# A change to a kernel

A Trainium2 kernel in raw Bass. Each change is traced through the code before it is run; then its result is given, and at the end why.

## The inputs

From the reference program:

~~~python
D_MODEL = 1024
BATCH = 1
SEQ = 512
DEPTH = 1
DEC_BATCH = 8
DEC_SEQ = 8
PAST_LEN = 1024
PAGE_SIZE = 128
HEAD_DIM = 64
N_Q_HEADS = 8
N_KV_HEADS = 2
GQA_GROUP = N_Q_HEADS // N_KV_HEADS
ATTN_WIDTH = N_Q_HEADS * HEAD_DIM
WINDOW = 128
ATTN_BLOCK = WINDOW
ROPE_THETA = 10000.0
N_GMLP_HEADS = 8
GMLP_HEAD_DIM = 64
GMLP_WIDTH = N_GMLP_HEADS * GMLP_HEAD_DIM
CHUNK = 128
MIX_WIDTH = ATTN_WIDTH + GMLP_WIDTH
Q_END = ATTN_WIDTH
K_END = Q_END + N_KV_HEADS * HEAD_DIM
V_END = K_END + N_KV_HEADS * HEAD_DIM
GU_END = V_END + GMLP_WIDTH
IN_WIDTH = GU_END + GMLP_WIDTH
N_MEM = 256
MEM_HEADS = 4
MEM_HEAD_DIM = 64
MEM_WIDTH = MEM_HEADS * MEM_HEAD_DIM
PEER_HEADS = 8
N_KEYS = 128
N_EXPERTS = N_KEYS * N_KEYS
PEER_TOPK = 16
D_KEY = 256
D_HALF = D_KEY // 2
PEER_BLOCK = 128
EPS = 1e-6
NEG_INF = -1e30
kernel_name = 'hymba_swa_sgu_peer_decode_step'
~~~

The reference program's inputs, by name, type and shape:

~~~text
x_prompt: float32 [1, 512, 1024]
x_sample: float32 [8, 8, 1024]
mem_prompt: float32 [1, 256, 1024]
cache_swa_k: float32 [1, 8, 128, 2, 64]
cache_swa_v: float32 [1, 8, 128, 2, 64]
cache_mem_k: float32 [1, 8, 256, 4, 64]
cache_mem_v: float32 [1, 8, 256, 4, 64]
g_mix: float32 [1, 1024]
w_in: float32 [1, 1024, 1792]
attn_sinks: float32 [1, 8]
g_sgu: float32 [1, 8, 64]
w_spatial: float32 [1, 8, 128, 128]
b_spatial: float32 [1, 8, 128]
g_attn_out: float32 [1, 512]
g_gmlp_out: float32 [1, 512]
w_out: float32 [1, 1024, 1024]
g_cross: float32 [1, 1024]
g_mem: float32 [1, 1024]
w_cq: float32 [1, 1024, 256]
w_mk: float32 [1, 1024, 256]
w_mv: float32 [1, 1024, 256]
w_co: float32 [1, 256, 1024]
g_ffn: float32 [1, 1024]
w_peer_q: float32 [1, 1024, 2048]
peer_sub_keys: float32 [1, 8, 2, 128, 128]
peer_u: float32 [1, 16384, 1024]
peer_v: float32 [1, 16384, 1024]
g_final: float32 [1024]
~~~

## The kernel

This version passes the check below. Parts that the changes do not touch are left out, as marked.

~~~python
from contextlib import ExitStack
import numpy as np
import concourse.bass as bass
from concourse import mybir
F32 = mybir.dt.float32
BF16 = mybir.dt.bfloat16
U32 = mybir.dt.uint32
ALU = mybir.AluOpType
ACT = mybir.ActivationFunctionType
AX_X = mybir.AxisListType.X
P = 128
D = 1024
KD = D // P
TILES = 5
# ... lines 15 to 22 left out
PHEADS, NKEYS, TOPK = 8, 128, 16
EPS = 1e-6
NEG = -1e30
LOWEST = -3.4028235e38
BLOCKS = 4 + 4 * PHEADS
# ... lines 28 to 39 left out
def shape_tables():
# ... lines 41 to 44 left out
    t["band"] = np.where((c[None] > r[:, None]) & (c[None] <= r[:, None] + P), 0.0, NEG)
    t["eps"] = np.full((P, 1), EPS)
    t["iota"] = np.broadcast_to(np.arange(TOPK), (P, TOPK))
# ... lines 48 to 95 left out
def hybrid_step(nc, I, O):
    ctx = ExitStack()
    with ctx:
# ... lines 99 to 106 left out
        band = sb("band", 2 * P)
        eps = sb("eps", 1)
        iota = sb("iota", TOPK)
# ... lines 110 to 117 left out
        ps = ctx.enter_context(nc.psum_tensor("ps", [P, 8 * 512], F32))
        def bank(n, w=512):
            return ps[:, n * 512:n * 512 + w]
        def v3(ap, a):
            return ap.rearrange("p (a b) -> p a b", a=a)
# ... lines 123 to 184 left out
        U_s = v3(R[:, 17408:18432], 4)
# ... lines 186 to 240 left out
        slots.append(x_res[:, 3 * D:5 * D])
        u_rows = [r[:, 0:D] for r in slots]
        v_rows = [r[:, D:ROW] for r in slots]
        mx, nmx, rs, es, rden = (stat[:, 8 * i:8 * i + 8] for i in range(1, 6))
# ... lines 245 to 282 left out
        h_std, h_rows, h_tr, h_T = (sem(n) for n in ("h_std", "h_rows", "h_tr", "h_T"))
        n_std, n_rows, n_tr, n_T = (sem(n) for n in ("n_std", "n_rows", "n_tr", "n_T"))
        p_std, p_rows, p_tr, p_T, p_q, p_qo = (sem(n) for n in ("p_std", "p_rows", "p_tr", "p_T", "p_q", "p_qo"))
        wo_done, x1_out = sem("wo_done"), sem("x1_out")
        qs_out, qs_T, qbd_out, qbd_zero = (sem(n) for n in ("qs_out", "qs_T", "qbd_out", "qbd_zero"))
        x2_out = sem("x2_out")
        mv_moved = sem("mv_moved")
        l_sc, l_max, l_exp, l_pT, l_pTo, l_pv, l_o, l_oT, l_oTo, l_wo, l_add = (
            sem(n) for n in ("l_sc", "l_max", "l_exp", "l_pT", "l_pTo", "l_pv", "l_o", "l_oT", "l_oTo", "l_wo",
                             "l_add"))
        a_qk, a_sc, a_max, a_exp, a_pT, a_pTo, a_pv, a_o = (
            sem(n) for n in ("a_qk", "a_sc", "a_max", "a_exp", "a_pT", "a_pTo", "a_pv", "a_o"))
        o_mm, o_add = sem("o_mm"), sem("o_add")
        f_std, f_tr, f_out = sem("f_std"), sem("f_tr"), sem("f_out")
        xn_ready = sem("xn_ready")
        pq_q, pq_qo, pq_t, pq_to, pq_s, pq_so = (sem(n) for n in ("pq_q", "pq_qo", "pq_t", "pq_to", "pq_s", "pq_so"))
        best_ready, gexp_ready, idx_ready = sem("best_ready"), sem("gexp_ready"), sem("idx_ready")
        landed = [sem(f"landed{i}") for i in range(len(slots))]
        gate_ready = sem("gate_ready")
        u_used, v_used = sem("u_used"), sem("v_used")
        gelu_ready, coef_ready, diag_ready, acc_added = (
            sem(n) for n in ("gelu_ready", "coef_ready", "diag_ready", "acc_added"))
        fin_std, fin_y = sem("fin_std"), sem("fin_y")
        last_sq, last_eps = sem("last_sq"), sem("last_eps")
        block = ctx.enter_context(nc.Block())
        G_MIX, G_MEM, G_MRG, G_CRS = range(4)
        def chain_of(eng, s):
            state = [0]
            def count(ins):
                ins.then_inc(s, 1)
                state[0] += 1
            def hold():
                eng.wait_ge(s, state[0])
            def chain(ins):
                count(ins)
                hold()
            return chain, count, hold
        def tile_of(b):
            return (b + 4) // 8
        def tile_end(t):
            return TOPK * (8 * t + 4)
        def starts_tile(b):
            return b == 0 or b % 8 == 4
        def slot_table():
            last = {}
            for g in range(BLOCKS * TOPK):
                held = max((p for p in SLOT_PHASES if p[0] <= g), key=lambda p: p[0])[1]
                n = min(held, key=lambda i: (last.get(i, -1), held.index(i)))
                last[n] = g
                yield n
        slot_of = list(slot_table())
        def arrivals(g):
            return 16 * slot_of[:g + 1].count(slot_of[g])
        def held_by(g):
            return max((e for e in range(g) if slot_of[e] == slot_of[g]), default=None)
        PREP_AT = {1: -1, 2: 122, 3: 200, 4: 210}
        QUERY_AT = {1: 5, 2: 134, 3: 208, 4: 218}
        CROSS_AT = {1: 8, 2: 138, 3: 222, 4: 244}
# ... lines 341 to 350 stand in the diff
            return (2 * r, 2 * r + 1, 4 + 2 * r, 5 + 2 * r)
        def out_tile(n):
            return 2 + n % 3 if n < 9 else (2, 3, 4)[n - 9]
        def x1_ready(t):
            return 8 + t
        PIECES = ((LO, LO, 0, 0), (HI, HI, 1, 0), (LO, HI, 0, 1), (HI, LO, 1, 1))
        FINAL_SLOT = {18: 0, 19: 1, 21: 2, 29: 3}
        @block.sync
        def _(sp):
            def load(dst, src, s):
                sp.dma_start(dst, src).then_inc(s, 16)
            load(gains[:, :], I["gains"][:, :], ld_gains)
            for i, (a, b) in enumerate(MKV_PARTS):
                k = slice(a, b)
                load(mem_T[:, k], v3(I["memT"][:, :], KD)[:, k], ld_mkv[i])
                load(w_mkv[:, k], v3(I["w_mkv"][:, :], KD)[:, k], ld_mkv[i])
            def load_xT(t):
                src = I["x_sampleT"] if t == 0 else I["x_promptT"][:, (t - 1) * D:t * D]
                load(tile_T(t), v3(src, KD), ld_xT[t])
            def load_win(c):
                a, b = CHUNKS[c]
                load(w_in[c], v3(I["w_in"][:, KD * a:KD * b], KD), ld_win[c])
            def load_wpq(h):
                n = W_ORDER.index(h)
                load(w_pq(h), v3(I["w_pq"][:, n * ROW:(n + 1) * ROW], KD), ld_wpq[h % 4])
            load_xT(1)
            load_win(0)
            load(eps[:, :], I["tab_eps"][:, :], ld_tab)
            load(xr(1), I["x_prompt"][0, 0:P, :], ld_x[1])
            load(rot, v3(I["tab_rot"][:, :], TILES), ld_rot)
            for c in range(1, 4):
                load_win(c)
            load_xT(0)
            flat = I["x_sample"].rearrange("a b d -> (a b) d")
            load(xr(0)[LO], flat, ld_x[0])
            load(xr(0)[HI], flat, ld_x[0])
            load(mem_x, I["mem_prompt"][0].rearrange("(t p) d -> p t d", p=P), ld_mem)
            load(ident[:, :], I["tab_ident"][:, :], ld_late)
            load_xT(2)
            load(xr(2), I["x_prompt"][0, P:2 * P, :], ld_x[2])
            load(vc, I["cache_swa_v"][0].rearrange("b w h d -> w b (h d)"), ld_swa)
            load(smask, v3(I["tab_smask"][:, :], 2), ld_swa)
            for name, dst in (("band", band), ("iota", iota), ("headsel", headsel), ("gather", gather)):
                load(dst[:, :], I["tab_" + name][:, :], ld_late)
            load(wsp, I["w_spT"][:, :, :], ld_gating)
            load(triu, I["tab_triu"][:, :], ld_gating)
            load(blocks, I["tab_blocks"][:, :], ld_gating)
            for c in range(2 * SAMPLES):
                load(w8[c * 8:(c + 1) * 8], I["w_spT"][0:8, :, 0:8], ld_gating)
            for t in range(3, TILES):
                load_xT(t)
                load(xr(t), I["x_prompt"][0, (t - 1) * P:t * P, :], ld_x[t])
            load(fold, I["tab_fold"][:, :], ld_ffn)
            sp.wait_ge(m_std, 1)
            load(kcT, v3(I["swa_kT"][:, :], SAMPLES), ld_swa)
            for name in ("k", "v"):
                sp.dma_start(O[f"swa_{name}_s"][0, :, 0:P - SAMPLE_LEN].rearrange("b w h d -> b (w h d)"),
# ... lines 408 to 439 left out
            load(g_ffn, I["g_ffn"][0:1, :].broadcast_to([P, D]), ld_ffn)
# ... lines 441 to 454 left out
            sp.wait_ge(v_used, max(g for g in range(BLOCKS * TOPK) if slot_of[g] == 9) + 1)
# ... lines 456 to 472 left out
            load(g_fin, I["g_final"].rearrange("(a d) -> a d", a=1).broadcast_to([P, D]), ld_ffn)
# ... lines 474 to 487 left out
        def _(pool):
# ... lines 489 to 491 left out
            small(g_sgu[:, :], I["g_sgu"].rearrange("a h d -> a (h d)").broadcast_to([P, 512]))
            small(sinks[:, :], I["attn_sinks"][0:1, :].broadcast_to([P, HEADS]))
            pool.wait_ge(w_masked, 1)
            pool.memset(q_bd, 0.0).then_inc(qbd_zero, 1)
            for b in range(BLOCKS):
                pool.wait_ge(idx_ready, b + 1)
                for k in range(TOPK):
                    g = b * TOPK + k
                    if held_by(g) is not None:
                        pool.wait_ge(v_used, held_by(g) + 1)
                    elif slot_of[g] == 0:
                        pool.wait_ge(h_tr, TILES - 1)
                        pool.wait_ge(stored, 16 * 4)
                    elif slot_of[g] in (1, 2):
                        pool.wait_ge(wo_done, 2)
                    elif slot_of[g] in (3, 4):
                        pool.wait_ge(wo_done, 3)
                    elif slot_of[g] == 9:
                        pool.wait_ge(x_std, TILES)
                    elif slot_of[g] == 5:
                        pool.wait_ge(p_q, 2)
                    elif slot_of[g] == 7:
                        pool.wait_ge(l_wo, 2)
                    elif slot_of[g] == 6:
                        pool.wait_ge(p_q, TILES)
                    elif slot_of[g] == 8:
# ... lines 518 to 522 left out
        def _(act):
# ... lines 524 to 666 left out
                act.wait_ge(pq_s, s + 1)
                if s > 0:
                    act.wait_ge(best_ready, s)
                act.activation(ss, v3(bank(5)[:, 256:512], 2), ACT.Copy).then_inc(pq_so, 1)
            def gates(s, m):
                act.wait_ge(best_ready, s + 1)
                act.activation(gate[:, m, :], bestv, ACT.Exp, bias=negtop, accum_out=esum).then_inc(gexp_ready, 1)
            queries_out(0)
            queriesT_out(0)
            scores_out(0)
            act.wait_ge(gvn_out, TILES)
            act.activation(mv_l, mv, ACT.Copy).then_inc(mv_moved, 1)
            gates(0, 0)
            def prep(t, step):
                if step == 0:
                    act.wait_ge(*((x1_out, 2) if t == 1 else (o_add, x1_ready(t))))
                    if t == 2:
                        act.wait_ge(u_used, 4 * TOPK)
                    if t == 3:
                        act.wait_ge(l_pv, t)
                    if t == 4:
                        act.wait_ge(p_tr, t + 1)
                    to = xn(1) if t == 1 else xn(0) if t == 2 else U_s.rearrange("p a b -> p (a b)")
                    row_norm(t, to, p_std, ss_c)
                elif step == 3:
                    act.wait_ge(p_q, t + 1)
                    act.activation(qcT(t), v3(bank(0 if t == 2 else 2)[:, 0:256], 2), ACT.Copy).then_inc(p_qo, 1)
            act.wait_ge(sgu_out, TILES)
            prep(1, 0)
            queries_out(1)
            queriesT_out(1)
            scores_out(1)
            def ffn(t, part):
                if part == 0:
                    act.wait_ge(l_add, 2 * t)
                    if t >= 2:
                        act.wait_ge(u_used, tile_end(t - 2))
                    row_norm(t, xn(t), f_std, ss_f)
                elif part in (5, 8):
                    h = (part - 5) // 3
                    act.wait_ge(f_tr, 2 * t + h)
                    act.activation(expert_T(t)[:, 4 * h:4 * h + 4, :], v3(bank(6), 4), ACT.Copy).then_inc(f_out, 1)
            def cross(t, step):
                if step == 4:
                    act.wait_ge(l_max, t + 1)
                    for i in range(MHEADS):
                        src = (BOTH if i < 2 else NEXT)[:, i % 2, :]
                        ins = act.activation(U_s[:, i, :], src, ACT.Exp, bias=nmx[:, i:i + 1], scale=0.125,
                                             accum_out=rs[:, i:i + 1])
                    ins.then_inc(l_exp, 1)
                elif step == 8:
                    act.wait_ge(l_pT, t + 1)
                    act.activation(U_p[:, 0:4, :], v3(bank(7), 4), ACT.Copy).then_inc(l_pTo, 1)
                    act.activation(U_p[:, 4:8, :], v3(bank(6), 4), ACT.Copy)\
                       .then_inc(l_pTo, 1)
                elif step == 15:
# ... lines 723 to 729 stand in the diff
                                       accum_out=rs[:, 4 + i:5 + i])
                    act.activation(es[:, 4:8], es[:, 4:8], ACT.Exp).then_inc(a_exp, 1)
                elif step == 8:
                    act.wait_ge(a_pT, u + 1)
                    act.wait_ge(*((a_pv, u) if u > 0 else (l_pv, 2)))
                    act.activation(U_p[:, 0:4, :], v3(bank(7), 4), ACT.Copy).then_inc(a_pTo, 1)
                    act.activation(U_p[:, 4:8, :], v3(bank(6), 4), ACT.Copy)\
                       .then_inc(a_pTo, 1)
                elif step == 13 and r == 1:
                    act.wait_ge(a_o, 2 * (t - 1))
                    chain(act.activation(U_p[:, 0:4, :], v3(OU, 4), ACT.Square, accum_out=ss_a[:, t:t + 1]))
                    act.activation(ss_a[:, t:t + 1], ss_a[:, t:t + 1], ACT.Sqrt, bias=eps[:, 0:1], scale=1.0 / 512)\
                       .then_inc(n_std, 1)
            def diagonal(b, k):
                g = b * TOPK + k
                col = slice(k, k + 1)
                act.wait_ge(u_used, g + 1)
                act.activation(hgelu[:, b % 2, col], hdot[:, b % 2, col], ACT.Gelu).then_inc(gelu_ready, 1)
                if k == 0:
                    act.wait_ge(gate_ready, b + 1)
                act.wait_ge(gelu_ready, g + 1)
                act.activation(coef[:, b % 2, col], gate[:, b % 4, col], ACT.Copy, scale=hgelu[:, b % 2, col])\
                   .then_inc(coef_ready, 1)
                if g >= DIAGS:
                    act.wait_ge(v_used, g - DIAGS + 1)
                act.wait_ge(coef_ready, g + 1)
                act.activation(diag[:, g % DIAGS, :], fold[:, 0:HALF], ACT.Copy, scale=coef[:, b % 2, col])\
                   .then_inc(diag_ready, 1)
            def final(t):
                act.wait_ge(acc_added, t + 1)
                spare = expert_T(1 if t == 3 else 2)
                chain(act.activation(spare, v3(xr(t), KD), ACT.Square, accum_out=stat[:, 64 + t:65 + t]))
                act.activation(stat[:, 64 + t:65 + t], stat[:, 64 + t:65 + t], ACT.Sqrt, bias=eps[:, 0:1],
                               scale=1.0 / D).then_inc(fin_std, 1)
            act.wait_ge(ld_ffn, 32)
            for b in range(BLOCKS):
                for k in range(TOPK):
                    g = b * TOPK + k
                    for n, step in query_steps(g):
                        if step == 9 and n > 1:
                            queries_out(n)
                        if step == 11 and n > 1:
                            queriesT_out(n)
                        if step == 13 and n > 1:
                            scores_out(n)
                        if step == 21:
                            gates(n, n % 4)
                    if k == 9 and b in FINAL_SLOT:
                        final(FINAL_SLOT[b])
                    diagonal(b, k)
                    for t, at in CROSS_AT.items():
                        cross(t, g - at)
                    for t, r, u, at in units():
                        unit(t, r, u, g - at)
                    for t in PREP_AT:
                        if g == PREP_AT[t]:
# ... lines 786 to 801 left out
        def _(dve):
            chain, _, _ = chain_of(dve, chain_v)
            def gains_of(g, a, b, w):
                return gains[:, g * KD + a:g * KD + b].unsqueeze(2).broadcast_to([P, b - a, w])
            def sample_sinks():
# ... lines 807 to 812 left out
                chain(dve.tensor_reduce(sinks_s[:, :], v3(tmp[:, 0:8], 2), AX_X, ALU.add))
            def mask_gating():
                dve.wait_ge(ld_gating, 16 * 19)
                dve.wait_ge(x_std, 3)
                dve.tensor_tensor(wsp, wsp, triu.unsqueeze(1).broadcast_to([P, HEADS, P]), ALU.mult)
                for h in range(HEADS):
                    ins = dve.tensor_tensor(w_smp[:, h, :].rearrange("p (b r) -> p b r", b=16),
                                            blocks.rearrange("p (b r) -> p b r", b=16),
                                            w8[:, h, :].unsqueeze(1).broadcast_to([P, 16, 8]), ALU.mult)
# ... lines 822 to 829 left out
            def rope(src, dst, t, n):
# ... lines 831 to 834 left out
                def ang(a, b, heads):
                    return rot[rows, t, a:b].unsqueeze(1).broadcast_to([nr, heads, b - a])
                dve.tensor_tensor(t3[:, :, 0:half], r3[:, :, half:HD], ang(HD, HD + half, n), ALU.mult)
                dve.tensor_tensor(t3[:, :, half:HD], r3[:, :, 0:half], ang(HD + half, 2 * HD, n), ALU.mult)
                if n == HEADS:
# ... lines 840 to 843 left out
                    for j in range(2):
                        ins = dve.tensor_tensor(o[:, j], o[:, j], t3[:, 4 * j:4 * j + 4], ALU.add)
                else:
                    o = dst[rows].rearrange("p (h d) -> p h d", d=HD)
                    chain(dve.tensor_tensor(o, r3, ang(0, HD, n), ALU.mult))
                    ins = dve.tensor_tensor(o, o, t3, ALU.add)
# ... lines 850 to 873 left out
            def gating_squares(t):
# ... lines 875 to 878 left out
                dve.tensor_reduce(gv_ss[r], t3[r], AX_X, ALU.add).then_inc(gv_ssq, 1)
                dve.wait_ge(gv_ssq, t + 1)
            def gating_values(t):
# ... lines 882 to 885 left out
                chain(dve.tensor_tensor(gv, gv, gv_r[r].unsqueeze(2).broadcast_to([r.stop - r.start, HEADS, HD]),
# ... lines 887 to 889 left out
            def gated(t):
# ... lines 891 to 893 left out
                chain(dve.tensor_tensor(t3[r], v3(bank(4 if t == 0 else 6)[r], HEADS),
                                        bias[r].unsqueeze(2).broadcast_to([r.stop - r.start, HEADS, HD]), ALU.add))
# ... lines 896 to 938 left out
            for j in range(4):
                ins = dve.scalar_tensor_tensor(s_smp[:, j, :], bank(5 + j // 2)[:, (j % 2) * 192:(j % 2) * 192 + 192],
                                               0.125, smask[:, j % 2, :], ALU.mult, ALU.add)
            chain(ins)
            chain(dve.tensor_reduce(mx[:, 0:4], s_smp, AX_X, ALU.max))
            for kv in range(KV):
                ins = dve.tensor_tensor(mx[:, 2 * kv:2 * kv + 2], mx[:, 2 * kv:2 * kv + 2],
                                        sinks_s[:, kv:kv + 1].broadcast_to([P, 2]), ALU.max)
            chain(ins)
            chain(dve.tensor_scalar(nmx[:, 0:4], mx[:, 0:4], -1.0, None, ALU.mult))
            for kv in range(KV):
                ins = dve.tensor_tensor(es[:, 2 * kv:2 * kv + 2], nmx[:, 2 * kv:2 * kv + 2],
                                        sinks_s[:, kv:kv + 1].broadcast_to([P, 2]), ALU.add)
# ... lines 952 to 954 left out
            chain(dve.tensor_tensor(rs[:, 0:4], rs[:, 0:4], es[:, 0:4], ALU.add))
            chain(dve.reciprocal(rden[:, 0:4], rs[:, 0:4]))
            chain(dve.tensor_tensor(spread.rearrange("p (j h) -> p j h", h=4),
                                    rden[:, 0:4].unsqueeze(2).broadcast_to([P, 4, 4]),
                                    headsel[:, :].unsqueeze(1).broadcast_to([P, 4, 4]), ALU.mult))
# ... lines 960 to 966 left out
            dve.tensor_tensor(o_exp.rearrange("p j (h d) -> p j h d", d=HD),
                              v3(bank(6)[:, 0:256], 4).unsqueeze(2).broadcast_to([P, 4, 4, HD]),
                              spread.rearrange("p (j h) -> p j h", h=4).unsqueeze(3).broadcast_to([P, 4, 4, HD]),
# ... lines 970 to 988 left out
            def add_halves(done, out):
                dve.wait_ge(done, 1)
                for c, rows in enumerate((LO, HI)):
                    to = xr(0)[LO, c * 512:(c + 1) * 512]
                    ins = dve.tensor_tensor(to, to, bank(7)[rows], ALU.add)
# ... lines 994 to 1011 left out
            chain(dve.tensor_reduce(mx_c, v3(bank(7), 2), AX_X, ALU.max))
# ... lines 1013 to 1018 left out
            chain(dve.scalar_tensor_tensor(s_one, v3(ps[:, 0:1024], HEADS), 0.125,
                                           band[:, P:2 * P].unsqueeze(1).broadcast_to([P, HEADS, P]), ALU.mult, ALU.add))
            chain(dve.tensor_reduce(mx, s_one, AX_X, ALU.max))
            chain(dve.tensor_tensor(mx, mx, sinks[:, :], ALU.max))
            chain(dve.tensor_scalar(nmx, mx, -1.0, None, ALU.mult))
            dve.tensor_tensor(es, nmx, sinks[:, :], ALU.add).then_inc(sc_max, 1)
            dve.wait_ge(l_exp, 1)
            chain(dve.reciprocal(rden_c, sum_c))
            chain(dve.tensor_tensor(spread[:, 0:8].rearrange("p (g h) -> p g h", h=4),
                                    rden_c.unsqueeze(2).broadcast_to([P, 2, 4]),
                                    headsel[:, :].unsqueeze(1).broadcast_to([P, 2, 4]), ALU.mult))
            dve.wait_ge(l_pv, 1)
            dve.tensor_tensor(o_m.rearrange("p g (h d) -> p (g h) d", d=HD), v3(bank(7), 8),
                              spread[:, 0:8].unsqueeze(2).broadcast_to([P, 8, HD]), ALU.mult).then_inc(l_o, 1)
# ... lines 1033 to 1043 left out
            chain(dve.tensor_tensor(rs, rs, es, ALU.add))
# ... lines 1045 to 1049 left out
            dve.tensor_tensor(o_one.rearrange("p (h d) -> p h d", d=HD), v3(bank(0), HEADS),
                              rden.unsqueeze(2).broadcast_to([P, HEADS, HD]), ALU.mult).then_inc(attn_out, 1)
# ... lines 1052 to 1056 left out
            def attn_take(t):
                dve.wait_ge(n_tr, t)
                dve.tensor_tensor(tile_T(t)[:, 0:4], v3(bank(1 if t == 1 else 6), 4), gains_of(G_MRG, 0, 4, P),
                                  ALU.mult).then_inc(n_T, 1)
# ... lines 1061 to 1064 left out
            def top16(values, vals, inds):
                chain(dve.max(vals[:, 0:8], values))
                chain(dve.max_index(inds[:, 0:8], vals[:, 0:8], values))
                chain(dve.match_replace(values, vals[:, 0:8], values, LOWEST))
                chain(dve.max(vals[:, 8:16], values))
                return dve.max_index(inds[:, 8:16], vals[:, 8:16], values)
            def top_keys(s, c):
                if c == 0:
                    dve.wait_ge(pq_so, s + 1)
                chain(top16(ss[:, c, :], topv[:, c, :], topi[:, c, :]))
            def best_pairs(s):
# ... lines 1076 to 1078 left out
                c3 = cand.rearrange("p (a b) -> p a b", a=TOPK)
                chain(dve.tensor_tensor(c3, topv[:, 0, :].unsqueeze(2).broadcast_to([P, TOPK, TOPK]),
                                        topv[:, 1, :].unsqueeze(1).broadcast_to([P, TOPK, TOPK]), ALU.add))
                chain(top16(cand, bestv, besti))
                dve.tensor_scalar(negtop, bestv[:, 0:1], -1.0, None, ALU.mult).then_inc(best_ready, 1)
            def experts_of(s, m):
                dve.tensor_scalar(parts[:, 0, :], besti, 4, None, ALU.logical_shift_right)
                chain(dve.tensor_scalar(parts[:, 1, :], besti, 15, None, ALU.bitwise_and))
                hot = onehot.rearrange("p (a b) -> p a b", b=TOPK)
                chain(dve.tensor_tensor(hot, parts.rearrange("p c k -> p (c k)").unsqueeze(2)
                                        .broadcast_to([P, 2 * TOPK, TOPK]),
                                        iota[:, :].unsqueeze(1).broadcast_to([P, 2 * TOPK, TOPK]), ALU.is_equal))
                hot4 = onehot.rearrange("p (c a b) -> p c a b", c=2, b=TOPK)
                for c in range(2):
                    ins = dve.tensor_tensor(hot4[:, c], hot4[:, c],
                                            topi[:, c, :].unsqueeze(1).broadcast_to([P, TOPK, TOPK]), ALU.mult)
                chain(ins)
                chain(dve.tensor_reduce(chosen.rearrange("p c k -> p (c k)"), hot, AX_X, ALU.add))
                if s >= 4:
                    last = (s - 4) * TOPK + TOPK - 1
                    dve.wait_ge(landed[slot_of[last]], arrivals(last))
                dve.scalar_tensor_tensor(idx[:, m, :], chosen[:, 0, :], float(NKEYS), chosen[:, 1, :],
                                         ALU.mult, ALU.add).then_inc(idx_ready, 1)
            def finish_gates(s, m):
                dve.wait_ge(gexp_ready, s + 1)
                chain(dve.reciprocal(rsum, esum))
                dve.tensor_scalar(gate[:, m, :], gate[:, m, :], rsum, None, ALU.mult).then_inc(gate_ready, 1)
            for c in range(2):
                top_keys(0, c)
            dve.wait_ge(mv_moved, 1)
            dve.wait_ge(mem_stored, 16 * 4)
            best_pairs(0)
            experts_of(0, 0)
            finish_gates(0, 0)
            dve.wait_ge(wo_done, 3)
            dve.tensor_tensor(xr(1), xr(1), ps[:, 1024:2048], ALU.add).then_inc(x1_out, 1)
            def prep_rows(t):
                if t == 1:
                    dve.wait_ge(x1_out, 2)
                xs = xn(1) if t == 1 else xn(0) if t == 2 else U_s.rearrange("p a b -> p (a b)")
                scale_rows(xs, xr(t), ALL, rs_c[:, t:t + 1], ss_c[:, t:t + 1], p_std, t + 2, p_rows)
            def prep_take(t):
                dve.wait_ge(p_tr, t + 2)
                dst = T1 if t == 1 else M(2) if t == 2 else U_p
                src = ps[:, 0:1024] if t == 2 else ps[:, 1024:2048]
                dve.tensor_tensor(dst, v3(src, KD), gains_of(G_CRS, 0, KD, P), ALU.mult).then_inc(p_T, 1)
            def cross(t, step):
                if step == 3:
                    dve.wait_ge(l_sc, t + 1)
                    if t > 1:
                        dve.wait_ge(l_exp, t)
                    dve.tensor_reduce(mx[:, 0:2], BOTH, AX_X, ALU.max)
                    chain(dve.tensor_reduce(mx[:, 2:4], NEXT, AX_X, ALU.max))
                    dve.tensor_scalar(nmx[:, 0:4], mx[:, 0:4], -0.125, None, ALU.mult).then_inc(l_max, 1)
                elif step == 12:
                    dve.wait_ge(l_exp, t + 1)
                    chain(dve.reciprocal(rden[:, 0:4], rs[:, 0:4]))
                    dve.wait_ge(l_pv, t + 1)
                    for j in range(2):
                        ins = dve.tensor_tensor(o_l.rearrange("p (c j d) -> p j c d", j=2, d=HD)[:, j],
                                                v3(bank(7)[:, j * P:(j + 1) * P], 2),
                                                rden[:, 2 * j:2 * j + 2].unsqueeze(2).broadcast_to([P, 2, HD]),
                                                ALU.mult)
                    ins.then_inc(l_o, 1)
                elif step == 19:
                    dve.wait_ge(l_wo, t + 1)
                    dve.tensor_tensor(xr(t)[:, 0:512], xr(t)[:, 0:512], bank(7), ALU.add).then_inc(l_add, 1)
# ... lines 1146 to 1169 stand in the diff
                elif step == 12:
                    dve.wait_ge(a_pv, u + 1)
                    if t > 2 and r == 0:
                        dve.wait_ge(n_tr, t - 1)
                    if u == 0:
                        dve.wait_ge(l_wo, 2)
                    for i in range(2):
                        ins = dve.tensor_tensor(OU[:, hs[2 * i] * HD:(hs[2 * i] + 2) * HD].rearrange("p (h d) -> p h d", d=HD),
# ... lines 1178 to 1186 stand in the diff
                dve.wait_ge(o_mm, n + 1)
                if n < 3 and t > 2:
                    dve.wait_ge(ld_x[t], 48)
                part = xr(t)[:, q * 256:(q + 1) * 256]
                dve.tensor_tensor(part, part, bank(7 - n % 2)[:, 0:256], ALU.add).then_inc(o_add, 1)
            def add_acc(t):
                dve.wait_ge(v_used, tile_end(t))
                for n, (tokens, rows, q, c) in enumerate(PIECES):
                    to = xr(t)[LO if t == 0 else tokens, c * 512:(c + 1) * 512]
                    ins = dve.tensor_tensor(to, to, bank(2 * (t % 2) + q)[rows], ALU.add)
                    if t == 0 and n in (0, 2):
                        chain(ins)
                ins.then_inc(acc_added, 1)
            def final(t):
                dve.wait_ge(ld_ffn, 48)
                dve.wait_ge(fin_std, t + 1)
                c = stat[:, 72 + t:73 + t]
                chain(dve.reciprocal(c, stat[:, 64 + t:65 + t]))
                dve.scalar_tensor_tensor(xr(t), xr(t), c, g_fin, ALU.mult, ALU.mult).then_inc(fin_y, 1)
            for b in range(BLOCKS):
                t = tile_of(b)
                if starts_tile(b):
                    dve.wait_ge(xn_ready, t + 1)
                for k in range(TOPK):
                    g = b * TOPK + k
                    dve.wait_ge(landed[slot_of[g]], arrivals(g))
                    if g >= 2 * TOPK:
                        dve.wait_ge(gelu_ready, g - 2 * TOPK + 1)
                    u = u_rows[slot_of[g]]
                    dve.tensor_tensor_reduce(u, u, xn(t), 1.0, 0.0, ALU.mult, ALU.add, hdot[:, b % 2, k:k + 1]).then_inc(u_used, 1)
# ... lines 1217 to 1224 stand in the diff
                            experts_of(n, n % 4)
                        if step == 23:
                            finish_gates(n, n % 4)
                    if k == 3 and b > 0 and starts_tile(b):
                        add_acc(t - 1)
                    if k == 12 and b in FINAL_SLOT:
                        final(FINAL_SLOT[b])
                    for t2, at in CROSS_AT.items():
                        cross(t2, g - at)
                    for t2, r, n, at in units():
                        unit(t2, r, n, g - at)
                    for n, at in enumerate(OUT_AT):
                        if g == at + 3:
                            out_add(n)
                    for t2, at in PREP_AT.items():
                        if g == at + (2 if t2 > 1 else 1):
                            prep_rows(t2)
                        if g == at + (6 if t2 > 1 else 5):
                            prep_take(t2)
                    for t2, at in FFN_AT.items():
                        if g == at + 2:
                            ffn(t2)
            t = TILES - 1
            dve.wait_ge(v_used, tile_end(t))
            for n, (tokens, rows, q, c) in enumerate(PIECES):
                to = xr(t)[tokens, c * 512:(c + 1) * 512]
                ins = dve.tensor_tensor(to, to, bank(2 * (t % 2) + q)[rows], ALU.add)
                if n % 2 == 1:
                    ins.then_inc(acc_added, 1)
            dve.wait_ge(last_sq, 1)
            dve.tensor_scalar(last_ss[:, 2:3], last_ss[:, 0:1], EPS, None, ALU.add).then_inc(last_eps, 1)
            dve.wait_ge(fin_std, TILES)
            chain(dve.reciprocal(last_ss[:, 3:4], last_ss[:, 1:2]))
            dve.wait_ge(acc_added, TILES + 1)
            for c in range(2):
                cols = slice(c * 512, (c + 1) * 512)
                dve.scalar_tensor_tensor(xr(t)[:, cols], xr(t)[:, cols], last_ss[:, 3:4], g_fin[:, cols], ALU.mult,
                                         ALU.mult).then_inc(fin_y, 1)
        @block.tensor
        def _(pe):
            def product(out, lhs, rhs, n=KD):
                for k in range(n):
                    ins = pe.matmul(out, lhs(k), rhs(k), start=(k == 0), stop=(k == n - 1))
                return ins
            pe.wait_ge(warm, 1)
            for _ in range(5):
                pe.matmul(bank(7)[:, 0:384], R[:, 8192:8320], R[:, 8192:8576], start=True, stop=True)
            for k in range(KD):
                for i, (a, _) in enumerate(MKV_PARTS):
                    if k == a:
                        pe.wait_ge(ld_mkv[i], 32)
                        pe.wait_ge(mg_ready, i + 1)
                for j in range(2):
                    ins = pe.matmul(bank(4 + j), mem_T[:, k, j * P:(j + 1) * P], w_mkv[:, k, :], start=(k == 0),
                                    stop=(k == KD - 1))
                    if k == KD - 1:
# ... lines 1281 to 1515 left out
            def q_mm(s, first=0, end=None):
# ... lines 1517 to 1523 left out
                steps = [(j, h, k) for k in range(KD) for j, h in enumerate(heads_of(s))]
                for j, h, k in steps[first:end]:
# ... lines 1526 to 1528 left out
                if end is None or end == len(steps):
# ... lines 1530 to 1561 left out
            pe.wait_ge(n_T, 1)
# ... lines 1563 to 1568 left out
            def prep(t, step):
                if step == 0:
# ... lines 1571 to 1573 left out
                    elif t == 2:
# ... lines 1575 to 1578 left out
                    xs = xn(1) if t == 1 else xn(0) if t == 2 else U_s.rearrange("p a b -> p (a b)")
# ... lines 1580 to 1608 left out
            def cross(t, step):
# ... lines 1610 to 1620 left out
                elif step == 6:
                    pe.wait_ge(l_exp, t + 1)
                    for i in range(8):
                        ins = pe.transpose(quarter(i // 2)[:, i % 2 * P:(i % 2 + 1) * P],
                                           U_s[:, i // 2, (i % 2) * P:(i % 2 + 1) * P], ident[:, :])
                    ins.then_inc(l_pT, 1)
                elif step == 9:
                    pe.wait_ge(l_pTo, 2 * t + 1)
                    pe.wait_ge(mv_moved, 1)
                    for i in range(MHEADS):
                        h = 2 * (i % 2) + i // 2
                        for c in range(2):
                            ins = pe.matmul(bank(7)[:, i * HD:(i + 1) * HD], U_p[:, i * 2 + c, :],
                                            mv_l[:, c, h * HD:(h + 1) * HD], start=(c == 0), stop=(c == 1))
                    ins.then_inc(l_pv, 1)
                elif step == 13:
                    pe.wait_ge(l_o, t + 1)
                    for c in range(2):
                        ins = pe.transpose(BOTH[:, c, 0:P], o_l[:, c * P:(c + 1) * P], ident[:, :])
                    ins.then_inc(l_oT, 1)
                elif step == 16:
                    pe.wait_ge(l_oTo, t + 1)
                    if t == 2:
                        pe.wait_ge(ld_wco, 32)
                    for c in range(2):
                        ins = product(bank(7 - c), lambda k: oT_l[:, k, :], lambda k: w_co[:, k, c * 512:(c + 1) * 512], 2)
                    ins.then_inc(l_wo, 1)
            def unit(t, r, u, step):
                keys = slice(27392 + (t - 2) * P, 27392 + t * P)
                if step == 0:
                    if u == 0:
                        pe.wait_ge(p_qo, 1)
                        pe.wait_ge(qkT_out, 2 * TILES)
                    else:
                        pe.wait_ge(a_sc, u)
                    for j in range(2):
                        for rows, q in ((LO, 2), (HI, 3)):
                            ins = pe.matmul(bank(q)[:, j * 256:(j + 1) * 256], qT_of(t)[rows, 2 * r + j, :], R[rows, keys], start=True, stop=True)
                    ins.then_inc(a_qk, 1)
                elif step == 6:
                    pe.wait_ge(a_exp, u + 1)
                    if u == 0:
                        pe.wait_ge(l_add, 2)
                    else:
                        pe.wait_ge(a_o, u)
                    if u == 1:
                        pe.wait_ge(f_out, 3)
                    if r == 1:
                        pe.wait_ge(n_T, t - 1)
                    for i in range(8):
                        ins = pe.transpose(quarter(i // 2)[:, i % 2 * P:(i % 2 + 1) * P],
                                           U_s[:, i // 2, (i % 2) * P:(i % 2 + 1) * P], ident[:, :])
                    ins.then_inc(a_pT, 1)
                elif step == 9:
                    pe.wait_ge(a_pTo, 2 * u + 2)
                    for i in range(4):
                        for c in range(2):
                            ins = pe.matmul(bank(7)[:, i * HD:(i + 1) * HD], U_p[:, 2 * i + c, :],
# ... lines 1679 to 1685 stand in the diff
                t, q = out_tile(n), n // 3
                pe.wait_ge(ld_wout, 32 + 16 * (q + 1))
                pe.wait_ge(n_T, t)
                if n >= 2:
                    pe.wait_ge(o_add, n - 1)
                product(bank(7 - n % 2)[:, 0:256], lambda k: M(t)[:, k, :], lambda k: w_piece[:, k, :]).then_inc(o_mm, 1)
            def expert(b, k):
                g, t = b * TOPK + k, tile_of(b)
                first, last = starts_tile(b) and k == 0, g + 1 == tile_end(t)
                if first and t >= 2:
                    pe.wait_ge(acc_added, t - 1)
                if first and t == 1:
                    pe.wait_ge(a_sc, 6)
                if first and t == 2:
                    pe.wait_ge(p_qo, 2)
                if first and t == 3:
                    pe.wait_ge(p_qo, 4)
                pe.wait_ge(diag_ready, g + 1)
                for tokens, rows, q, c in PIECES:
                    ins = pe.matmul(bank(2 * (t % 2) + q)[rows], diag[tokens, g % DIAGS, :],
                                    v_rows[slot_of[g]][tokens, c * 512:(c + 1) * 512], start=first, stop=last)
                ins.then_inc(v_used, 1)
            pe.wait_ge(attn_out, 2)
            for b in range(BLOCKS):
                for k in range(TOPK):
                    g = b * TOPK + k
                    for t, r, u, at in units():
                        if g > at:
                            unit(t, r, u, g - at)
                    for t, r, u, at in units():
                        if g == at:
                            unit(t, r, u, 0)
                    for n, at in enumerate(OUT_AT):
                        if g == at:
                            out_piece(n)
                    for t in PREP_AT:
                        if g == PREP_AT[t] + (3 if t > 1 else 2):
                            prep(t, 0)
                        for c in range(2):
                            if g == QUERY_AT[t] + c:
                                prep(t, 1 + c)
                    for t, at in CROSS_AT.items():
                        cross(t, g - at)
                    for t, at in FFN_AT.items():
                        ffn(t, g - at)
                    expert(b, k)
                    for n, step in query_steps(g):
                        if n > 1 and step < KD:
                            w = len(heads_of(n))
                            q_mm(n, w * step, w * step + w)
                        if n > 1 and step == 9:
                            q_T(n)
                        if n > 1 and step == 11:
                            scores(n)
_INS = ['x_prompt', 'x_sample', 'mem_prompt', 'cache_swa_k', 'cache_swa_v', 'cache_mem_v', 'attn_sinks', 'g_sgu',
        'w_co', 'g_ffn', 'g_final']
_OUTS = {"y_p": (1, 512, D), "y_s": (8, 8, D), "swa_k_p": (1, 1, P, KV, HD), "swa_v_p": (1, 1, P, KV, HD),
         "mem_k": (1, 1, NMEM, MHEADS, HD), "mem_v": (1, 1, NMEM, MHEADS, HD),
         "swa_k_s": (1, 8, P, KV, HD), "swa_v_s": (1, 8, P, KV, HD), "sgu_v": (1, 8, 8, HEADS, HD)}
def kernel(**inputs):
    import concourse.bacc as _bacc
    from concourse.bass_utils import run_bass_kernel_spmd as _run
    nc = _bacc.Bacc("TRN2", target_bir_lowering=False, num_devices=1)
    arrays, I, O = {}, {}, {}
# ... lines 1750 to 1752 left out
        I[name] = nc.dram_tensor(f"in_{name}", a.shape, F32, kind="ExternalInput").ap()
    for name, a in laid_out({k: np.asarray(v) for k, v in inputs.items()}).items():
        arrays[f"in_{name}"] = a
        I[name] = nc.dram_tensor(f"in_{name}", a.shape, F32, kind="ExternalInput").ap()
# ... lines 1757 to 1764 left out
~~~

## The check

Each version is built for the chip and then run in the instruction-level simulator with its race detector on. The run must end, and the outputs must be finite and agree with the reference within bounds. A version can fail by a data race, a semaphore race, a deadlock, NaN or inf, wrong values, a read of memory that it has not written, or a refusal by the build. The simulator fills memory that was never written with NaN and refuses most reads of bytes that still belong to an earlier tile.

## Change 1, to the kernel above

~~~diff
--- before.py
+++ after.py
@@ -341,10 +341,21 @@
         FFN_AT = {1: 28, 2: 158, 3: 268, 4: 16 * 23 + 2}
         UNIT_AT = (22, 29, 36, 43, 50, 57)
         OUT_AT = (75, 79, 83, 89, 93, 97, 103, 107, 111, 117, 121, 125)
+        LATE = {4: 8, 12: 7}
+        QUICK = (12,)
         def query_at(s):
-            return (s - 2) * TOPK + (8 if s in (4, 12) else 0)
+            return (s - 2) * TOPK + LATE.get(s, 0)
         def query_steps(g):
-            return [(s, g - query_at(s)) for s in range(BLOCKS) if 0 <= g - query_at(s) < 2 * TOPK]
+            steps = []
+            for s in range(BLOCKS):
+                d = g - query_at(s)
+                if s in QUICK and 0 <= d < KD // 2:
+                    steps += [(s, 2 * d), (s, 2 * d + 1)]
+                elif s in QUICK and KD // 2 <= d < 2 * TOPK:
+                    steps.append((s, d + KD // 2))
+                elif s not in QUICK and 0 <= d < 2 * TOPK:
+                    steps.append((s, d))
+            return steps
         def units():
             return ((2 + u // 2, u % 2, u, at) for u, at in enumerate(UNIT_AT))
         def heads_in(r):
@@ -723,7 +734,7 @@
                     act.wait_ge(l_oT, t + 1)
                     act.activation(oT_l, BOTH[:, :, 0:P], ACT.Copy).then_inc(l_oTo, 1)
             def unit(t, r, u, step):
-                if step == 4:
+                if step == 5:
                     act.wait_ge(a_max, u + 1)
                     for i in range(4):
                         act.activation(U_s[:, i, :], U_s[:, i, :], ACT.Exp, bias=nmx[:, 4 + i:5 + i],
@@ -1146,24 +1157,24 @@
                     dve.tensor_tensor(xr(t)[:, 512:1024], xr(t)[:, 512:1024], bank(6), ALU.add).then_inc(l_add, 1)
             def unit(t, r, u, step):
                 hs = heads_in(r)
-                if step == 3:
+                if step == 4:
                     dve.wait_ge(a_qk, u + 1)
                     if u > 0:
                         dve.wait_ge(a_pT, u)
                     else:
                         dve.wait_ge(l_pT, 2)
-                    over = band[:, :].unsqueeze(1).broadcast_to([P, 2, 2 * P])
-                    dve.scalar_tensor_tensor(U_s[:, 0:2, :], v3(bank(2), 2), 0.125, over, ALU.mult, ALU.add)
-                    dve.scalar_tensor_tensor(U_s[:, 2:4, :], v3(bank(3), 2), 0.125, over, ALU.mult, ALU.add).then_inc(a_sc, 1)
-                    dve.wait_ge(a_sc, u + 1)
                     if u > 0:
                         dve.wait_ge(a_exp, u)
+                    for i in range(4):
+                        ins = dve.tensor_tensor_reduce(U_s[:, i, :], v3(bank(2 + i // 2), 2)[:, i % 2], band[:, :], 0.125,
+                                                       LOWEST, ALU.add, ALU.max, mx[:, 4 + i:5 + i])
+                    ins.then_inc(a_sc, 1)
+                    dve.wait_ge(a_sc, u + 1)
                     sk = v3(sinks[:, :], 2)[:, :, 2 * r:2 * r + 2]
-                    chain(dve.tensor_reduce(mx[:, 4:8], U_s, AX_X, ALU.max))
                     chain(dve.tensor_tensor(v3(mx[:, 4:8], 2), v3(mx[:, 4:8], 2), sk, ALU.max))
                     chain(dve.tensor_scalar(nmx[:, 4:8], mx[:, 4:8], -1.0, None, ALU.mult))
                     dve.tensor_tensor(v3(es[:, 4:8], 2), v3(nmx[:, 4:8], 2), sk, ALU.add).then_inc(a_max, 1)
-                elif step == 7:
+                elif step == 8:
                     dve.wait_ge(a_exp, u + 1)
                     chain(dve.tensor_tensor(rs[:, 4:8], rs[:, 4:8], es[:, 4:8], ALU.add))
                     chain(dve.reciprocal(rden[:, 4:8], rs[:, 4:8]))
@@ -1178,9 +1189,9 @@
                                                 v3(bank(7)[:, i * P:(i + 1) * P], 2),
                                                 rden[:, 4 + 2 * i:6 + 2 * i].unsqueeze(2).broadcast_to([P, 2, HD]), ALU.mult)
                     ins.then_inc(a_o, 1)
-                elif step == 15 and r == 1:
+                elif step == 16 and r == 1:
                     attn_scaled(t, OU)
-                elif step == 20 and r == 1:
+                elif step == 21 and r == 1:
                     attn_take(t)
             def out_add(n):
                 t, q = out_tile(n), n // 3
@@ -1217,8 +1228,8 @@
                     for n, step in query_steps(g):
                         if n == 1 and step in (16, 17):
                             top_keys(1, step - 16)
-                        if n > 1 and step in (14, 15):
-                            top_keys(n, step - 14)
+                        if n > 1 and step in (15, 16):
+                            top_keys(n, step - 15)
                         if step == 18:
                             best_pairs(n)
                         if step == 20:
@@ -1679,7 +1690,7 @@
                                             v_rows_of(t - 1 + c)[:, (i // 2) * HD:(i // 2 + 1) * HD], start=(c == 0),
                                             stop=(c == 1))
                     ins.then_inc(a_pv, 1)
-                elif step == 17 and r == 1:
+                elif step == 18 and r == 1:
                     pe.wait_ge(a_pTo, 2 * min(u + 2, 6))
                     attn_T(t, OU, bank(6))
             def out_piece(n):
~~~

### Trace

**Step 1. The diff, hunk by hunk.**
- Hunk 1: adds `LATE` and `QUICK`. Block 12's query start moves from 168 to 167, and its eight product steps are issued two per trip. All four engines read `query_steps`.
- Hunk 2: ACT unit exp moves from step 4 to 5 (`U_s`, `rs`, `es`, `a_max`, `a_exp`).
- Hunk 3: DVE unit scores move from step 3 to 4. Two `scalar_tensor_tensor` and one `tensor_reduce` become four `tensor_tensor_reduce` from banks 2 and 3 into `U_s` and `mx[:, 4:8]`. The `a_exp` wait moves ahead of them. The sums go from step 7 to 8.
- Hunk 4: DVE `attn_scaled` goes 15→16 and `attn_take` 20→21.
- Hunk 5: `top_keys` for n > 1 goes from steps 14, 15 to 15, 16.
- Hunk 6: PE `attn_T` into bank 6 goes 17→18.

**Step 2. Does the quick block skip or repeat a step?** `query_at(12)` = 160 + 7 = 167. d = 0..3 gives the pairs (0,1), (2,3), (4,5), (6,7) at g = 167..170. d = 4 gives step 8 at 171, and d = 31 gives step 35. Steps 9, 11, 13, 15, 16, 18, 20, 21 and 23 fall at g = 172, 174, 176, 178, 179, 181, 183, 184 and 186, once each. Blocks 4 and 11 keep 40 and 144. Nothing is lost.

**Step 3. Are block 12's inputs and shared buffers ready?** `FFN_AT[2]` = 158, so ACT's parts 5 and 8 write `expert_T(2)` at g = 163 and 166, issued before PE's g = 167. The waits inside `q_mm` (1517 to 1523) are left out. For block 11, `best_pairs` is at 162, `experts_of` at 164, `gates` at 165 and `finish_gates` at 167, all earlier than block 12's matching uses at 178 and later. Block 13 starts at 176; its `scores_out` at 189 waits `best_ready` 13, which is given at 181. Gate row 0 was last read by block 8, whose last g is 143. The printed lines show no cycle.

**Step 4. Later `top_keys`.** For s = 5, query start 48: ACT `scores_out` is at 61, and `top_keys` at 63 and 64 begins with `dve.wait_ge(pq_so, s + 1)`. `experts_of(4)`, the last reader of the old `topi`, is at 60 on the same queue. `best_pairs(5)` at 66 follows step 16. For s = 2 they fall at 15 and 16, with `best_pairs` at 18. Closed.

**Step 5. Is the new `tensor_tensor_reduce` legal and equal?** The existing call `(u, u, xn(t), 1.0, 0.0, ALU.mult, ALU.add, hdot…)` fixes the arguments: scale, then start value, since swapping them would zero the product. The new scale is 0.125 and the start for max is `LOWEST`. Whether the scale acts before or after the add, an unmasked entry is 0.125·s; a masked one is -1e30 or -1.25e29, and its exp is 0 either way.

Each operand is [P, 256]: half of bank 2 or 3, `band`, and `U_s[:, i, :]` (1024/4). i = 0..3 gives banks 2, 2, 3, 3 and halves 0, 1, 0, 1, as before. Only one input is in PSUM; the Trainium skill's PSUM page allows at most one PSUM tensor input for VectorE. Operands are legal and values agree.

**Step 6. Ordering inside the scores.** `ins.then_inc(a_sc, 1)` sits on the fourth op, and `dve.wait_ge(a_sc, u + 1)` precedes the read of `mx`. VectorE's queue is strict FIFO by the TensorE page, so the fourth op's completion follows the others. `U_s` is guarded by `a_pT` u, and by `l_pT` 2 for u = 0. PE's next scores wait `a_sc` u before overwriting banks 2 and 3, and tile 1's first expert waits `a_sc` 6. `nmx` and `es` are rewritten after the `a_exp` wait. Closed.

**Step 7. Could the later steps deadlock?** Unit 3 on PE, step 6, is at g = 49 and waits `n_T` 2; `attn_take(2)` is now at 29 + 21 = 50. DVE's path to trip 50 needs `landed` for g = 50. Its gather needs only an earlier slot holder consumed, and PE has finished expert 48. That holds with two or more slots in rotation; `SLOT_PHASES` is left out.

Unit 5, step 6, is at g = 63 and waits `n_T` 3; `attn_take(3)` is at 64, needing `n_tr` 3 from PE at 61. DVE's `add_acc(0)`, which needs `v_used` 64, comes only at 67. No printed line closes a cycle.

**Step 8. Bank 6 around `attn_T`.** For unit 1, PE writes bank 6 at g = 47, having waited `a_pTo` 6 at g = 45, so ACT's copy of unit 2 is over. Unit 3's transposes into bank 6 wait `n_T` 2, so the take is over. Unit 5 has no later unit to wait on its behalf: `attn_T(4, …, bank(6))` is at 57 + 18 = 75 and `attn_take(4)` at 57 + 21 = 78.

**Step 9. What holds the next writer of bank 6 back from `attn_take(4)`?** `OUT_AT` = 75, 79, … is unchanged. `out_piece(0)` at 75 uses bank 7. `out_piece(1)` at 79 writes `bank(7 - n % 2)[:, 0:256]`, which is bank 6. Its waits are `ld_wout` 48 and `pe.wait_ge(n_T, t)` with t = `out_tile(1)` = 3; the `o_add` wait needs n ≥ 2. Tile 4's take makes `n_T` 4, as unit 3's use of `n_T` 2 for tile 2 shows, so value 3 does not cover it. Only `out_piece(2)` waits 4.

**Step 10. Is there a transitive order?** PE's last DVE-derived wait before g = 79's `out_piece` is expert(78): `diag_ready` 79, from ACT's `diagonal(78)`, which waits `u_used` 79. DVE increments that on the `tensor_tensor_reduce` of trip 78, and `attn_take(4)` is issued after it, in the units loop of that trip. Formerly the take was at trip 77, ahead of that increment on the same FIFO, so the chain covered it. Now it is just outside.

Other PE work at 76..78: block 6 is at steps 12 to 14, which PE ignores, and cross, prep and ffn are inactive. No other wait arises. So a TensorE write to bank 6 and a VectorE read of all 512 columns of bank 6 are unordered. The PSUM page calls overlapping accesses to one bank and quadrant a collision the hardware does not arbitrate.

**Step 11. Weighing.** The query retiming and the reduction close on printed lines; the deadlock suspicions do not mature. The fault is the one-trip delay of `attn_take(4)` to g = 78 against `out_piece(1)` at 79, whose wait on `n_T` 3 is too weak. In practice the take may finish while ACT builds the diagonal, but nothing orders it, and a race detector looks at order. The forecast is a data race on PSUM bank 6.

Verdict before the run: it fails with a data race (chance of passing: 8 in 100).

### Result

The version failed with a data race.

~~~text
PsumBankConflict: PSUM bank conflict (core 0): PE WRITE(ps) and the earlier DVE READ(ps) both use PSUM bank 6, partitions 0-31, and nothing orders them: the earlier instruction is DVE instruction #618 and engine PE is only synchronized with DVE instructions through #617.
Prior Instruction I-8378 : DVE TensorTensor wait:S[n_tr]>=4 out=[dt.float32@R_set+21504:[[30272, 128], [1, 512]]] in=[dt.float32@ps_set+3072:[[4096, 128], [1, 512]], dt.float32@gains_set+16:[[48, 128], [1, 4], [0, 128]]] op=AluOpType.mult  update:S[n_T]++1
Current Instruction I-12997 :  PE Matmult wait:S[n_T]>=3 out=[dt.float32@ps_set+3072:[[4096, 128], [1, 256]]] in=[dt.float32@R_set+17408:[[30272, 128], [1, 256]], dt.float32@R_set+20480:[[30272, 128], [1, 128]]] start_tensor_calc=True stop_tensor_calc=False tile_size=(128, 128) tile_position=(0, 0) 
~~~

## Trying a fix

Steps 9 and 10 found this: DVE #618, I-8378, is `attn_take(4)` reading bank 6; I-12997 is PE's `out_piece(1)`, waiting `n_T` 3 while synchronized only through #617. Piece 1 must wait `n_T` 4; the takes for tiles 2 and 3 are already covered.

~~~diff
--- before.py
+++ after.py
@@ -1697,5 +1697,5 @@
                 t, q = out_tile(n), n // 3
                 pe.wait_ge(ld_wout, 32 + 16 * (q + 1))
-                pe.wait_ge(n_T, t)
+                pe.wait_ge(n_T, 4 if n == 1 else t)
                 if n >= 2:
                     pe.wait_ge(o_add, n - 1)
~~~

The fourth `n_T` increment is on `attn_take(4)` itself, so PE writes bank 6 only after that read. The take at trip 78 needs `n_tr` 4 from PE at 75 and nothing from PE's trip 79, so no cycle appears. The risk is a later fault that this one hid, likely around block 12's earlier query, whose `q_mm` waits are left out; its printed dates look sound. Chance of passing: 85 in 100.

The patched version passed the check.

The pass confirms that the fourth `n_T` count orders the bank 6 read before `out_piece(1)`; the patched version was not run on a chip. It cures the fault and keeps the whole change, giving up any overlap of that read and write. "Piece 1 must wait `n_T` 4" is too strong: `OUT_AT[1]` = 80 would order it through `expert(79)`, untried. The forecast's doubt about `q_mm` rested on left-out lines, as it said.

## Why change 1 failed

The deciding rule is on the Trainium skill's PSUM page: two engines in one bank and quadrant at the same time collide, unarbitrated. Before the change, the take stood ahead of the dot product whose `u_used` count reached PE through ACT and `expert(78)`. On a chip the read could therefore return wrong data, with a collision error, if the two overlap; whether its timing makes them overlap was not run.

The trace in hindsight. The forecast was right, and steps 8 to 10 decided it.

Step 9 is false in "Only `out_piece(2)` waits 4": `out_tile` also gives 4 for n = 5, 8 and 11. Step 11 is too strong in "The query retiming and the reduction close on printed lines": step 3 itself left `q_mm`'s waits unseen, and `ffn`'s call on ACT is also left out. Step 1 is unsupported in "All four engines read `query_steps`": the printed lines show ACT, DVE and PE reading it. Step 7 rested partly on the unseen `SLOT_PHASES`. The patched version keeps the retiming, the reduction and the later unit steps and passed, which settles those doubts for the simulator.

To carry over. When a read is moved later on its engine, recheck whether the next writer's own wait counts that read, or whether only a later increment on the reader's queue covered it.
